# A change to a kernel

A Trainium2 kernel in raw Bass. Each change is traced through the code before it is run; then its result is given, and at the end why.

## The inputs

From the reference program:

~~~python
D_MODEL = 1024
BATCH = 1
SEQ = 512
DEPTH = 2
HEAD_DIM = 64
NSA_HEADS = 8
NSA_KV_HEADS = 2
NSA_WIDTH = NSA_HEADS * HEAD_DIM
NSA_KV_WIDTH = NSA_KV_HEADS * HEAD_DIM
CMP_BLOCK = 32
CMP_STRIDE = 16
CMP_HIDDEN = 256
SEL_BLOCK = 64
SEL_TOPK = 16
WINDOW = 512
NSA_Q_BLOCK = 64
DIFF_HEADS = 4
DIFF_QK_WIDTH = 2 * DIFF_HEADS * HEAD_DIM
DIFF_V_WIDTH = DIFF_HEADS * 2 * HEAD_DIM
DIFF_Q_BLOCK = 128
D_FF = -(-8 * D_MODEL // (3 * 256)) * 256
ROPE_THETA = 500000.0
ROPE_FRACTION = 4
ALPHA = (2 * DEPTH) ** 0.25
BETA = (8 * DEPTH) ** -0.25
EPS = 1e-5
NEG_INF = -1e30
FORCE_SCORE = 1e9
IN_SIZES = (NSA_WIDTH, NSA_KV_WIDTH, NSA_KV_WIDTH, NSA_KV_WIDTH, NSA_KV_WIDTH,
            NSA_KV_WIDTH, NSA_KV_WIDTH, NSA_HEADS * 3,
            DIFF_QK_WIDTH, DIFF_QK_WIDTH, DIFF_V_WIDTH, 2 * D_MODEL)
IN_COLS = sum(IN_SIZES)
kernel_name = "hybrid_nsa_diffattn_deepnorm_adaln"
_drawn_inputs = setup_inputs
def setup_inputs(seed: int = 0) -> dict:
    key = jax.random.key(seed)
    ks = jax.random.split(key, 24)
    nrm = lambda k, shape, s: jax.random.normal(k, shape, jnp.float32) * s
    L = DEPTH
    return {
        "x": nrm(ks[0], (BATCH, SEQ, D_MODEL), 1.0),
        "c": nrm(ks[1], (BATCH, D_MODEL), 1.0),
        "w_ada": nrm(ks[2], (L, D_MODEL, 6 * D_MODEL), 0.1 * D_MODEL ** -0.5),
        "b_ada": nrm(ks[3], (L, 6 * D_MODEL), 0.01),
        "w_in": nrm(ks[4], (L, D_MODEL, IN_COLS), D_MODEL ** -0.5),
        "cmp_pe_k": nrm(ks[5], (L, CMP_BLOCK, HEAD_DIM), 0.1),
        "cmp_w1_k": nrm(ks[6], (L, CMP_BLOCK * HEAD_DIM, CMP_HIDDEN), (CMP_BLOCK * HEAD_DIM) ** -0.5),
        "cmp_w2_k": nrm(ks[7], (L, CMP_HIDDEN, HEAD_DIM), CMP_HIDDEN ** -0.5),
        "cmp_pe_v": nrm(ks[8], (L, CMP_BLOCK, HEAD_DIM), 0.1),
        "cmp_w1_v": nrm(ks[9], (L, CMP_BLOCK * HEAD_DIM, CMP_HIDDEN), (CMP_BLOCK * HEAD_DIM) ** -0.5),
        "cmp_w2_v": nrm(ks[10], (L, CMP_HIDDEN, HEAD_DIM), CMP_HIDDEN ** -0.5),
        "diff_lambda": nrm(ks[11], (L, 4, HEAD_DIM), 0.1),
        "diff_norm_g": 1.0 + nrm(ks[12], (L, 2 * HEAD_DIM), 0.02),
        "w_branch_nsa": nrm(ks[13], (L, NSA_WIDTH, D_MODEL), BETA * NSA_WIDTH ** -0.5),
        "w_branch_diff": nrm(ks[14], (L, DIFF_V_WIDTH, D_MODEL), BETA * DIFF_V_WIDTH ** -0.5),
        "w_out": nrm(ks[15], (L, D_MODEL, D_MODEL), BETA * D_MODEL ** -0.5),
        "ln1_g": 1.0 + nrm(ks[16], (L, D_MODEL), 0.02),
        "ln1_b": nrm(ks[17], (L, D_MODEL), 0.01),
        "w_ffn_in": nrm(ks[18], (L, D_MODEL, 2 * D_FF), D_MODEL ** -0.5),
        "w_ffn_out": nrm(ks[19], (L, D_FF, D_MODEL), BETA * D_FF ** -0.5),
        "ln2_g": 1.0 + nrm(ks[20], (L, D_MODEL), 0.02),
        "ln2_b": nrm(ks[21], (L, D_MODEL), 0.01),
    }
def setup_inputs(seed=0):
    import zlib
    import numpy as np
    out = dict(_drawn_inputs(seed))
    spreads = {}
    factors = {'b_ada': 5.884,
     'cmp_pe_k': 8.0,
     'cmp_w1_k': 8.0,
     'cmp_w2_k': 7.938,
     'cmp_pe_v': 8.0,
     'cmp_w1_v': 3.2,
     'diff_lambda': 4.672,
     'diff_norm_g': 28.269,
     'ln1_b': 3.658,
     'ln2_b': 3.727}
    for name, (base, spread) in spreads.items():
        noise = np.random.default_rng([zlib.crc32(name.encode()), seed]).standard_normal(out[name].shape)
        drawn = base * np.exp(spread * noise) if base else spread * noise
        out[name] = __import__('jax').numpy.asarray(drawn.astype(out[name].dtype))
    for name, factor in factors.items():
        out[name] = (out[name] * factor).astype(out[name].dtype)
    return out
~~~

## The kernel

This version passes the check below. Parts that the changes do not touch are left out, as marked.

~~~python
import math
from contextlib import ExitStack
import numpy as np
import concourse.bass as bass
from concourse import mybir
D_MODEL, SEQ, DEPTH = 1024, 512, 2
HEAD_DIM, NSA_HEADS, DIFF_HEADS = 64, 8, 4
NSA_WIDTH, NSA_KV_WIDTH = 512, 128
CMP_BLOCK, CMP_STRIDE, CMP_HIDDEN = 32, 16, 256
D_FF = -(-8 * D_MODEL // (3 * 256)) * 256
ROPE_THETA, ROPE_FRACTION = 500000.0, 4
ALPHA = (2 * DEPTH) ** 0.25
# ... lines 13 to 17 left out
LAMBDA_INIT = [0.8 - 0.6 * math.exp(-0.3 * l) for l in range(DEPTH)]
P = 128
TT = SEQ // P
KD = D_MODEL // P
KF = D_FF // P
NC = (SEQ - CMP_BLOCK) // CMP_STRIDE + 1
NCP = 32
KJ = CMP_BLOCK * HEAD_DIM // P
V_ADA, V_LN1G, V_LN1B, V_LN2G, V_LN2B, V_NORM, V_PEK, V_PEV, V_ROWS = 0, 48, 56, 64, 72, 80, 81, 97, 113
C_COS, C_SIN, C_ID, C_ANY, C_LAM = 0, 512, 1024, 1152, 1154
C_MASKS = C_LAM + DEPTH
# ... lines 29 to 59 left out
NQ = 3
SLOT = KD * P
def ready_counts():
    total, out = [0] * NS, []
    for g in range(DEPTH * len(JOBS)):
# ... lines 65 to 71 left out
    return (f"fo{int(name[2:]) // FO_PARTS}" if name[:2] == "fo"
            else f"yd{name[2:]}" if name[:2] == "br" else name)
# ... lines 74 to 81 stand in the diff
        return (last - first) * (VSG_WIDTH if name in VSG else VD_WIDTH)
# ... lines 83 to 89 stand in the diff
        if reader(job) == name:
            nl, ni = divmod(l * len(SPLIT) + i + NQ - 1, len(SPLIT))
            if nl < DEPTH and SPLIT[ni] not in FIRST_SPLIT + FOURTH_SPLIT and (nl, SPLIT[ni]) not in FIRST_LAYER_SPLIT:
                out.append((nl, SPLIT[ni]))
    return out
RAW = ["ksl", "kwn"] + [f"{a}{i}" for a in ("kd", "qd") for i in range(4)]
ROPE = ["ksl", "kwn"] + [f"{a}{i}" for a in ("qn", "kd", "qd") for i in range(4)]
# ... lines 97 to 116 left out
ADA_GROUPS = [(0, j) for j in range(2, 6)] + [(l, j) for l in range(1, DEPTH) for j in range(6)]
# ... lines 118 to 123 left out
FIRST = ("kc", "vc", "ksl")
PAIRS = KD // 2
ROW_LOADS, VEC_LOADS = 8 * DEPTH, 4 * DEPTH
NA = 2
# ... lines 128 to 135 left out
def build(nc, x, w_ada, b_ada, c, w_in, pe_k, w1_k, w2_k, pe_v, w1_v, w2_v, lam, norm_g,
          w_bn, w_bd, w_o, ln1_g, ln1_b, w_f1, w_f2, ln2_g, ln2_b, consts, out):
    fp32, fp32r, bf16 = mybir.dt.float32, mybir.dt.float32r, mybir.dt.bfloat16
    ALU, ACT, AX = mybir.AluOpType, mybir.ActivationFunctionType, mybir.AxisListType
    ctx = ExitStack()
    with ctx:
        def sb(name, shape, dt=fp32):
            return ctx.enter_context(nc.sbuf_tensor(name, shape, dt))
        def sem(name):
            return ctx.enter_context(nc.semaphore(name))
# ... lines 146 to 152 left out
        def at(name, first, n, dt=fp32):
            return nc.alloc_sbuf_tensor_at(name, [P, n, SEQ], dt, offset=arena_at + 4 * SEQ * first)
# ... lines 155 to 180 left out
        u_hi = at("u_hi", 46, KD, fp32r)
        u_lo = at("u_lo", 46 + KD, KD, fp32r)
        mix_hi = at("mix_hi", 20, KD, fp32r)
        mix_lo = at("mix_lo", 20 + KD, KD, fp32r)
        squares_of = at("squares0", 20, KD), at("squares1", 46, KD)
# ... lines 186 to 192 stand in the diff
        ada_acc3 = at("ada_acc3", 44, 2)[:, :, :].rearrange("p a n -> p (a n)")
        ada_first = [at(f"ada_first{j}", first, KD) for j, first in enumerate((0, 8, 36, 16))]
        probs = probs_all[:, :, :].rearrange("p (r h) k -> p r h k", r=2)
        probsT = probsT_all[:, :, :].rearrange("p (r h) k -> p r h k", r=2)
        k_dup = k_dup_all[:, :, :].rearrange("p (b g) t -> p b g t", b=2)
        vd_tok = vd_all[:, :, :]
        v_tok = v_all[:, :, :].rearrange("p a (i n) -> p (a i) n", n=256)
        kc2 = kc2_all[:, :, :].rearrange("p (w g) t -> p w g t", w=2)
        flat = flat_all[:, :, :].rearrange("p (w a) (b n) -> p w (a b) n", w=2, n=2 * NCP)
# ... lines 202 to 206 left out
        lam_in = lam_in_all[:, 0, :].rearrange("p (l a d) -> p l a d", l=DEPTH, a=4)
# ... lines 208 to 216 left out
        raw = sb("raw", [P, 2, SEQ])
        t1 = sb("t1", [P, SEQ])[:, :]
# ... lines 219 to 221 left out
        v_cmp = sb("v_cmp", [P, 2, 256])
# ... lines 223 to 226 left out
        d_mix = sb("d_mix", [P, 2])
        d_sq = sb("d_sq", [P, TT * 4])
        sil = raw[:, :, :]
        cst = sb("cst", [P, C_MASKS])
        cos, sin, ident = cst[:, C_COS:C_COS + SEQ], cst[:, C_SIN:C_SIN + SEQ], cst[:, C_ID:C_ID + P]
        ident_b = sb("ident_b", [P, P], bf16)
        mask_b = sb("mask_b", [P, P + TT * P], bf16)
# ... lines 234 to 237 left out
        vec = sb("vec", [P, DEPTH, V_ROWS])
        lam_s = sb("lam_s", [P, DEPTH, 2])
        neg_lam = sb("neg_lam", [P, DEPTH])
        norm_s = sb("norm_s", [P, DEPTH])
        w2k = sb("w2k", [P, DEPTH, 2, 2, HEAD_DIM])
        w2v = sb("w2v", [P, DEPTH, 2, HEAD_DIM])
        c_silu = sb("c_silu", [P, KD])
        ada_acc = sb("ada_acc", [P, D_MODEL])
        ada = sb("ada", [P, DEPTH, 48])
        gate1 = sb("gate1", [P, DEPTH, 2, KD])
        mul_u = sb("mul_u", [P, 2, KD])
# ... lines 249 to 253 left out
        banks = ctx.enter_context(nc.psum_tensor("banks", [P, 8, SEQ], fp32))
# ... lines 255 to 259 left out
        rows_ps, cols_ps = banks[:, 6, :], banks[:, 7, :]
# ... lines 261 to 266 left out
        const_in = sem("const_in")
        x_in = [sem(f"x_in{j}") for j in range(PAIRS)]
        vec_in = sem("vec_in")
# ... lines 270 to 274 left out
        first_in = [sem(f"first_in{k}") for k in range(KD)]
        rows_summed = sem("rows_summed")
        rows_saved = sem("rows_saved")
        cols_turned = sem("cols_turned")
        pair_ready = sem("pair_ready")
        ada_ready = [sem(f"ada_ready{s}") for s in range(NA)]
        ada_added = sem("ada_added")
        ada_summed = sem("ada_summed")
        ada_saved = sem("ada_saved")
# ... lines 284 to 289 stand in the diff
        x_turned = sem("x_turned")
        x_saved = sem("x_saved")
# ... lines 292 to 305 left out
        u_high = sem("u_high")
        u_raw = sem("u_raw")
        mix_high = sem("mix_high")
        mix_ready = sem("mix_ready")
        merged_sum = sem("merged_sum")
        merged_high = sem("merged_high")
# ... lines 312 to 317 stand in the diff
        max_done = sem("max_done")
        exp_done = sem("exp_done")
# ... lines 320 to 386 left out
        def token_bank(i):
            return banks[:, 4 + i, :]
# ... lines 389 to 392 left out
        def cols(w, lo, hi):
            return w[:, lo:hi].rearrange("(k p) n -> p k n", p=P)
        def weights_in(eng, l, name):
            g = l * len(JOBS) + JOB_AT[name]
            eng.wait_ge(slot_ready[g % NS], READY[g])
# ... lines 398 to 404 stand in the diff
        def _(sp):
            def wait_read(l, name):
                sp.wait_ge(split_lo, split_job(l, name) + 1)
            def load_w1(l, n):
                if n == 0 and l == 0:
                    sp.wait_ge(x_turned, KD)
# ... lines 411 to 417 stand in the diff
                src = (w1_k, w1_v)[w][l, W1_ROWS * part:W1_ROWS * (part + 1), :]
                sp.dma_start(w1[:, w, 4 * part:4 * part + 4, :], src.rearrange("(j p) n -> p j n", p=P))\
                    .then_inc(w1_in, 16)
            def load(l, name):
# ... lines 422 to 426 left out
                if name in TOKEN_ROWS:
# ... lines 428 to 430 left out
                    for lo, hi in ([(IN_AT["vsl"], IN_AT["kwn"]), (IN_AT["vwn"], IN_AT["q_d"])] if name in VSG
                                   else [(IN_AT["v_d"], IN_AT["g_m"])]):
                        src = w_in[l, first * P:last * P, lo:hi].rearrange("(k p) n -> p k n", p=P)
                        sp.dma_start(dst[:, :, at:at + hi - lo], src).then_inc(slot_ready[s], 16)
# ... lines 435 to 451 left out
                for src in srcs:
                    n = src.shape[1]
                    dst = slot[:, k * P:(k + n) * P].rearrange("p (k n) -> p k n", n=P)
                    sp.dma_start(dst, src).then_inc(slot_ready[s], 16)
                    k += n
            def load_pair(j):
                part = slice(2 * P * j, 2 * P * (j + 1))
                sp.dma_start(x_tok[:, :, part], x[0, :, part].rearrange("(i p) n -> p i n", p=P)).then_inc(x_in[j], 16)
                for half in range(2):
                    rows = w_ada[0, 4 * P * half:4 * P * (half + 1), :]
                    for a in range(2):
                        src = rows[:, D_MODEL * a + 2 * P * j:D_MODEL * a + 2 * P * (j + 1)]
                        sp.dma_start(ada_first[j][:, 4 * half:4 * half + 4, 2 * P * a:2 * P * (a + 1)],
                                     src.rearrange("(k p) n -> p k n", p=P)).then_inc(first_in[2 * j + half], 16)
            sp.dma_start(c_rows[0:KD], c[0].rearrange("(k p) -> k p", p=P)).then_inc(c_loaded, 16)
            sp.dma_start(c_rows[KD:3 * KD], b_ada[0, 0:2 * D_MODEL].rearrange("(k p) -> k p", p=P)).then_inc(c_loaded, 16)
            sp.dma_start(cst[:, C_ID:C_MASKS], consts[:, C_ID:C_MASKS]).then_inc(ident_in, 16)
            load_pair(0)
            sp.wait_ge(first_in[0], 32)
            load(0, JOBS[0])
            load(0, JOBS[1])
            sp.wait_ge(first_in[1], 32)
            load_pair(1)
            load(0, JOBS[2])
            sp.wait_ge(first_in[2], 32)
            load_pair(2)
            sp.wait_ge(first_in[4], 32)
            load_pair(3)
            load(0, JOBS[3])
            sp.dma_start(cst[:, 0:C_ID], consts[:, 0:C_ID]).then_inc(const_in, 16)
            sp.dma_start(mask_in[:, :, :].rearrange("p a n -> p (a n)")[:, 0:P + TT * P],
                         consts[:, C_MASKS:C_COLS]).then_inc(const_in, 16)
# ... lines 484 to 489 left out
            for i in range(TT - 1):
                sp.wait_ge(out_dve, i + 1)
                sp.dma_start(out[0, i * P:(i + 1) * P, :], x_tok[:, i, :]).then_inc(stored, 16)
            for half in range(2):
                cut = slice(SEQ * half, SEQ * (half + 1))
                sp.wait_ge(out_dve, TT + half)
                sp.dma_start(out[0, (TT - 1) * P:TT * P, cut], x_tok[:, TT - 1, cut]).then_inc(stored, 16)
            sp.wait_ge(stored, 16 * (TT + 1))
        @block.gpsimd
        def _(pool):
            def load_slices(first, last):
                for n in range(first, last):
                    (l, j), k = ADA_GROUPS[n // KD], n % KD
                    if n >= NA:
                        pool.wait_ge(ada_added, n - NA + 1)
                    pool.dma_start(ada_ring[:, n % NA, :],
                                   w_ada[l, k * P:(k + 1) * P, j * D_MODEL:(j + 1) * D_MODEL])\
                        .then_inc(ada_ready[n % NA], 16)
            for l in range(DEPTH):
                for at, src in ((V_ADA, b_ada[l].rearrange("(m p) -> m p", p=P)),
                                (V_LN1G, ln1_g[l].rearrange("(m p) -> m p", p=P)),
                                (V_LN1B, ln1_b[l].rearrange("(m p) -> m p", p=P)),
                                (V_LN2G, ln2_g[l].rearrange("(m p) -> m p", p=P)),
                                (V_LN2B, ln2_b[l].rearrange("(m p) -> m p", p=P)),
                                (V_NORM, norm_g[l:l + 1, :]),
# ... lines 515 to 522 stand in the diff
        @block.scalar
        def _(act):
            count = [0]
            def link(ins):
                count[0] += 1
                ins.then_inc(act_chain, 1)
                act.wait_ge(act_chain, count[0])
            act.wait_ge(c_turned, 1)
# ... lines 531 to 547 stand in the diff
                        wait_tokens(act, ll, SPLIT[before])
                    elif part is None or part == FO_PARTS - 1:
                        wait_done(act, ll, reader(SPLIT[before]))
                    else:
                        act.wait_ge(part_read, (ll * KD + m) * (FO_PARTS - 1) + part + 1)
                nc.scalar.activation(split_slot(l, name)[0], src, ACT.Copy).then_inc(split_hi, 1)
            def prepare_behind(l, name):
                for job in prepared_at(l, name):
                    prepare(*job)
            def sub_layer_input(n, m, src, scale, bias):
                nc.scalar.activation(u_hi[:, m, :], src, ACT.Identity, bias=bias, scale=scale).then_inc(u_high, 1)
                if n * KD + m >= 2:
                    act.wait_ge(u_ready, n * KD + m - 1)
                nc.scalar.activation(raw[:, m % 2, :], src, ACT.Identity, bias=bias, scale=scale)\
                    .then_inc(u_raw, 1)
            for j in range(PAIRS):
                act.wait_ge(rows_summed, j + 1)
                nc.scalar.activation(first_rows, rows_ps, ACT.Copy).then_inc(rows_saved, 1)
                if j < 2:
                    prepare(0, ("kc", "ksl")[j])
# ... lines 568 to 577 stand in the diff
                wait_done(act, l, name)
                nc.scalar.activation(dst, bank_of(l, name), ACT.Copy, scale=scale)\
                    .then_inc(saved(l, name), 1)
            def save_raw(l, name, r, scale=1.0):
                prepare_behind(l, name)
                if r == 0:
                    act.wait_ge(u_ready, (2 * l + 1) * KD)
                elif r >= 2:
                    act.wait_ge(rope_done, l * 14 + ROPE.index(RAW[r - 2]) + 1)
                wait_done(act, l, name)
                nc.scalar.activation(raw[:, r % 2, :], bank_of(l, name), ACT.Copy, scale=scale)\
# ... lines 589 to 593 left out
            def layernorm(l, which):
# ... lines 595 to 611 left out
                nc.scalar.activation(ln_s[:, 2, :], ln_s[:, 2, :], ACT.Sqrt, bias=eps[:, :]).then_inc(std_ready, 1)
# ... lines 613 to 615 left out
                for m in range(0 if last else KD):
# ... lines 617 to 619 left out
                    sub_layer_input(n + 1, m, res[:, m, :], mul_u[:, w, m:m + 1], add_u[:, w, m:m + 1])
                if not last:
                    prepare(l + which, FOURTH_SPLIT[which])
            def residual(which, m):
                nc.scalar.activation(res[:, m, :], res[:, m, :], ACT.Identity, bias=add_r[:, which, m:m + 1],
                                     scale=mul_r[:, which, m:m + 1]).then_inc(res_ready, 1)
# ... lines 626 to 633 stand in the diff
                    nc.scalar.activation(kc2[0:64, 0, g, :], src, ACT.Copy)
# ... lines 635 to 643 stand in the diff
                    save_raw(l, name, r)
                if l == 0:
                    prepare(0, "vsg2")
                    prepare(0, "qn0")
                for name in VSG:
                    prepare_behind(l, name)
                for i in range(TT):
                    act.wait_ge(token_done, 2 * TT * l + i + 1)
                    nc.scalar.activation(gates[:, i, :, :].rearrange("p h b -> p (h b)"),
                                         token_bank(i)[:, 256:VSG_WIDTH], ACT.Copy)
                    nc.scalar.activation(v_tok[:, i, :], token_bank(i)[:, 0:256], ACT.Copy).then_inc(v_saved, 1)
                for i in range(4):
                    save(l, f"qn{i}", q_raw[:, i, :], HEAD_DIM ** -0.5)
                    if l:
                        residual(1, i)
                    if i == 1:
# ... lines 660 to 665 stand in the diff
                for r, name in enumerate(RAW[2:], 2):
                    save_raw(l, name, r, HEAD_DIM ** -0.5 if name[:2] == "qd" else 1.0)
                    if l and name[:2] == "kd":
# ... lines 669 to 674 stand in the diff
                        s = score_step(l, t)
                        N = (i + 1) * P
                        act.wait_ge(max_done, s + 1)
                        if kind == "cmp":
                            nc.scalar.activation(probs[:, s % 2, 0, 0:256], probs[:, s % 2, 0, 0:256],
                                                 ACT.Exp).then_inc(exp_done, 1)
# ... lines 681 to 713 left out
                nc.scalar.activation(d_sq[:, :], d_sq[:, :], ACT.Sqrt, bias=eps[:, :],
                                     scale=1.0 / (2 * HEAD_DIM)).then_inc(dstd_ready, 1)
# ... lines 716 to 719 left out
                def split_mixer(src, first):
                    for c in range(4):
                        nc.scalar.activation(mix_hi[:, first + c, :], src[:, c, :], ACT.Copy).then_inc(mix_high, 1)
# ... lines 723 to 745 left out
                for f in range(KF):
# ... lines 747 to 757 left out
                    nc.scalar.activation(h_hi[:, f, :], h_raw[:, f, :], ACT.Copy).then_inc(h_high, 1)
# ... lines 759 to 762 left out
        def _(dve):
            V = nc.vector
            count = [0]
            def link(ins):
                count[0] += 1
                ins.then_inc(dve_chain, 1)
                dve.wait_ge(dve_chain, count[0])
            def prepare(l, name):
                n = split_job(l, name)
                src = weights_in(dve, l, name)
                hi, lo = split_slot(l, name)
                dve.wait_ge(split_hi, n + 1)
                V.tensor_tensor(lo, src, hi.bitcast(fp32), ALU.subtract).then_inc(split_lo, 1)
            def prepare_behind(l, name):
                for job in prepared_at(l, name):
                    prepare(*job)
# ... lines 779 to 782 left out
            V.tensor_copy(vec[:, 0, 0:2 * KD], banks[:, 3, KD:3 * KD]).then_inc(vec_saved, 1)
# ... lines 784 to 787 left out
            def first_pair(j):
                at = ada[:, 0, 0:2 * KD].rearrange("p (a k) -> p a k", a=2)[:, :, 2 * j:2 * j + 2]
                bias = vec[:, 0, 0:2 * KD].rearrange("p (a k) -> p a k", a=2)[:, :, 2 * j:2 * j + 2]
# ... lines 791 to 794 left out
                V.tensor_scalar(mul_u[:, 0, 2 * j:2 * j + 2], ada[:, 0, KD + 2 * j:KD + 2 * j + 2], 1.0, None, ALU.add)\
                    .then_inc(pair_ready, 1)
            def add_ada(g, k):
                n = g * KD + k
                acc, w, c_k = ada_sum(g), ada_ring[:, n % NA, :], c_silu[:, k:k + 1]
                dve.wait_ge(ada_ready[n % NA], 16 * (n // NA + 1))
                if k == 0:
                    V.tensor_scalar(acc, w, c_k, None, ALU.mult).then_inc(ada_added, 1)
                else:
                    dve.wait_ge(ada_added, n)
                    V.scalar_tensor_tensor(acc, w, c_k, acc, ALU.mult, ALU.add).then_inc(ada_added, 1)
            def add_ada_ffn(n):
                add_ada(ADA_FFN + n // KD, n % KD)
            def save_ada(g):
# ... lines 809 to 819 left out
                V.memset(d_mix[:, 0:1], 0.0).then_inc(ada_saved, 1)
# ... lines 821 to 824 left out
            def fold(l, at_g, at_b, scale1, shift, to_u, to_r, signal):
# ... lines 826 to 831 left out
                V.memset(d_mix[:, 0:1], 0.0).then_inc(signal, 1)
            def rope(l, r, src, outs_of):
# ... lines 834 to 840 left out
                V.memset(d_mix[:, 1:2], 0.0).then_inc(rope_done, 1)
            def layernorm(l, which):
# ... lines 843 to 851 left out
                for m in range(KD):
# ... lines 853 to 858 left out
                    V.scalar_tensor_tensor(res[:, m, :], bank_of(l, names[m]), gate1[:, l, which, m:m + 1],
                                           res[:, m, :], ALU.mult, ALU.add).then_inc(saved(l, names[m]), 1)
# ... lines 861 to 878 left out
                    elif 2 <= m < KD - 1:
                        wait_saved(dve, l, names[m])
                        ins = V.tensor_tensor(t2, t2, res[:, m, :], ALU.add)
# ... lines 882 to 901 left out
                V.tensor_tensor(var_s, square_col, square_s, ALU.subtract).then_inc(var_ready, 1)
                dve.wait_ge(std_ready, n + 1)
                V.reciprocal(rstd_s, var_s).then_inc(rstd_saved, 1)
                for m in range(KD + 1):
                    if m < KD:
# ... lines 907 to 911 left out
                        V.tensor_tensor(res[:, m, :], res[:, m, :], rstd_ps, ALU.mult).then_inc(normed, 1)
# ... lines 913 to 917 left out
            def prepare_half(l, name, half):
                n, part = split_job(l, name), slice(half * SLOT // 2, (half + 1) * SLOT // 2)
                src = weights_in(dve, l, name)
                hi, lo = split_slot(l, name)
# ... lines 922 to 924 left out
            def normalize_out(n, mean_s, square_s, var_s, rstd_s):
# ... lines 926 to 939 left out
                V.tensor_tensor(var_s, out_var, square_s, ALU.subtract).then_inc(var_ready, 1)
# ... lines 941 to 953 left out
            def sub_layer_low(n, m):
                dve.wait_ge(u_high, n * KD + m + 1)
                dve.wait_ge(u_raw, n * KD + m + 1)
                V.tensor_tensor(u_lo[:, m, :], raw[:, m % 2, :], u_hi[:, m, :].bitcast(fp32), ALU.subtract)\
                    .then_inc(u_ready, 1)
            for j in range(PAIRS):
                save_x(2 * j)
                save_x(2 * j + 1)
# ... lines 962 to 990 stand in the diff
                V.tensor_tensor(mix_lo[:, k, :], src, mix_hi[:, k, :].bitcast(fp32), ALU.subtract)\
                    .then_inc(mix_ready, 1)
            def merged_low(l, m):
                dve.wait_ge(merged_high, l * KD + m + 1)
# ... lines 995 to 1041 stand in the diff
                    rope(l, 2 + i, q_raw[:, i, :], [(q_rot[:, i, :], slice(0, P))])
                    if l == 0:
                        add_ada(0, i)
                def save_hidden():
# ... lines 1046 to 1048 left out
                    for m in range(2):
                        last = V.tensor_copy(
                            hid_rep[:, m],
                            src[:, m, 1, :].rearrange("p (g n) -> p g n", g=2).unsqueeze(2)
                            .to_broadcast([P, 2, 4, NCP]))
# ... lines 1054 to 1059 stand in the diff
                            last = V.tensor_copy(
                                v_cmp[32 * r:32 * r + 32, g, 64 * r:64 * r + 64],
                                bank_of(l, "kv2")[32 * r:32 * r + 32, 64 + 64 * g:128 + 64 * g])
                    last.then_inc(saved(l, "kv2"), 1)
                for a, first, dst in (("kd", 6, kdT), ("qd", 10, qdT)):
                    for i in range(4):
                        prepare_behind(l, f"{a}{i}")
                        wait_saved(dve, l, f"{a}{i}")
                        rope(l, first + i, raw[:, RAW.index(f"{a}{i}") % 2, :], [(dst[:, i, :], slice(0, P))])
# ... lines 1069 to 1082 left out
                def mix(t):
                    if t:
# ... lines 1085 to 1088 left out
                        if kind == "cmp":
# ... lines 1090 to 1096 left out
                            V.tensor_tensor(p_all, p_all, coef[:, 0, :].unsqueeze(2).to_broadcast([P, 8, NCP]),
                                            ALU.mult).then_inc(mix_done, 1)
# ... lines 1099 to 1122 left out
                def maximum(t):
                    if t < STEPS:
# ... lines 1125 to 1142 left out
                        else:
                            V.tensor_reduce(neg_max[:, s % 2, 0:2 * E].rearrange("p (h e) -> p h e", h=2),
                                            scores[:, 0:2, 0:E * N].rearrange("p h (e n) -> p h e n", e=E),
                                            AX.X, ALU.max, negate=True).then_inc(max_done, 1)
# ... lines 1147 to 1157 left out
                def save_diff(i):
# ... lines 1159 to 1162 left out
                    link(V.tensor_tensor(od, diff_ps.rearrange("p (h e) -> p h e", h=4),
                                         d_rs[:, 0, :].unsqueeze(2).to_broadcast([P, 4, P]), ALU.mult))
                    V.memset(d_mix[:, 1:2], 0.0).then_inc(out_saved, 1)
                def square_diff(i):
                    sq, od = t2.rearrange("p (h e) -> p h e", h=4), q_raw[:, :, i * P:(i + 1) * P]
                    link(V.tensor_tensor(sq, od, od, ALU.mult))
                    ins = V.tensor_reduce(d_sq[:, 4 * i:4 * i + 4], sq, AX.X, ALU.add)
                    if i == TT - 1:
                        ins.then_inc(dsq_ready, 1)
                    else:
                        link(ins)
                for t in range(STEPS):
# ... lines 1175 to 1180 stand in the diff
                    if SEQUENCE[t][0] and SEQUENCE[t][1] == DIFF_SAVE:
                        save_diff(SEQUENCE[t][0] - 1)
                    elif SEQUENCE[t][0] and SEQUENCE[t][1] == DIFF_SQUARE:
# ... lines 1184 to 1193 left out
                for i in range(TT):
                    od = q_raw[:, :, i * P:(i + 1) * P]
                    V.tensor_tensor(od, od, d_sq[:, 4 * i:4 * i + 4].unsqueeze(2).to_broadcast([P, 4, P]),
                                    ALU.mult).then_inc(dnorm_ready, 1)
# ... lines 1198 to 1201 left out
                for i in range(TT):
                    dve.wait_ge(turn_done, turn_step(l, STEPS + i) + 1)
                    V.tensor_scalar(q_raw[:, :, i * P:(i + 1) * P],
                                    turned[:, i % 2, :].rearrange("p (h t) -> p h t", h=4),
                                    norm_s[:, l:l + 1], None, ALU.mult).then_inc(turn_dve, 1)
# ... lines 1207 to 1211 left out
                for m in range(KD):
# ... lines 1213 to 1217 left out
                    V.tensor_tensor(t1, bank_of(l, f"yn{m}"), gm(m), ALU.mult).then_inc(saved(l, f"yn{m}"), 1)
# ... lines 1219 to 1223 left out
                    V.tensor_tensor(merged_raw[:, m, :], t1, t2, ALU.add).then_inc(merged_sum, 1)
# ... lines 1225 to 1232 left out
                for f in range(KF + 1):
# ... lines 1234 to 1243 left out
                    if f:
                        dve.wait_ge(h_high, l * KF + f)
                        V.tensor_tensor(h_lo[:, f - 1, :], h_raw[:, f - 1, :],
                                        h_hi[:, f - 1, :].bitcast(fp32), ALU.subtract).then_inc(h_ready, 1)
# ... lines 1248 to 1252 left out
        def _(pe):
            M = nc.tensor.matmul
# ... lines 1255 to 1260 left out
            def turn_x(k):
                pe.wait_ge(x_in[k // 2], 16)
                if k >= 3:
                    pe.wait_ge(u_ready, k - 2)
                elif k == 1:
                    pe.wait_ge(vec_saved, 1)
                for i in range(TT):
                    last = nc.tensor.transpose(banks[:, 2 + k % 3, i * P:(i + 1) * P],
                                               x_tok[:, i, k * P:(k + 1) * P], ident)
                last.then_inc(x_turned, 1)
            def sum_rows(j, half):
                pe.wait_ge(first_in[2 * j + half], 32)
                if j and not half:
                    pe.wait_ge(rows_saved, j)
                for g in range(4):
                    k = 4 * half + g
                    last = M(rows_ps[32 * g:32 * g + 32, :], c_pad[:, k, :], ada_first[j][:, k, :],
                             start=half == 0, stop=half == 1)
                if half:
                    last.then_inc(rows_summed, 1)
            def turn_columns(j):
                pe.wait_ge(rows_saved, j + 1)
                for m in range(4):
                    last = nc.tensor.transpose(cols_ps[:, P * m:P * (m + 1)], first_rows[:, P * m:P * (m + 1)], ident)
                last.then_inc(cols_turned, 1)
            def first_products(name, k):
                pe.wait_ge(u_ready, k + 1)
                if k == 0:
                    take_split(0, name)
                last = product(bank_of(0, name), split_slot(0, name), (u_hi, u_lo), k, k, k == 0, k == KD - 1)
                if k == KD - 1:
                    done(0, name, last)
            pe.wait_ge(c_loaded, 32)
            nc.tensor.transpose(banks[:, 3, 0:3 * KD], c_rows, ident[0:3 * KD, 0:3 * KD]).then_inc(c_turned, 1)
# ... lines 1295 to 1327 left out
            def block_mean(l, which):
                wait_saved(pe, l, ("wo0", "fo0")[which])
                M(shift_ps, ones[:, :], res[:, 0, :], start=True, stop=True).then_inc(shift_done, 1)
# ... lines 1331 to 1341 left out
            def project_first(l, names, src, high, ready, count):
                out = [take_bank(l, name) for name in names]
                sh, sl = src
                for k in range(KD):
                    block = slice(k * P, (k + 1) * P)
                    pe.wait_ge(high, count + k + 1)
                    if k == KD - 1:
                        for j, (name, bank) in enumerate(zip(names, out)):
# ... lines 1350 to 1352 left out
                            if j == 0:
                                pe.wait_ge(ready, count + k + 1)
# ... lines 1355 to 1511 left out
            def mean_and_variance(l, which):
# ... lines 1513 to 1567 left out
                nc.tensor.transpose(mean_turned, ln_rows[:, 0, :], ident).then_inc(mean_col_turned, 1)
                pe.wait_ge(square_rows_saved, n + 1)
                nc.tensor.transpose(square_turned, ln_rows[:, 1, :], ident).then_inc(square_col_turned, 1)
                pe.wait_ge(mean_saved, n + 1)
                spread(mean_ps, 0).then_inc(mean_spread, 1)
                keep_busy(2)
# ... lines 1574 to 1598 stand in the diff
                if l:
                    project_first(l, FIRST, (u_hi, u_lo), u_high, u_ready, 2 * l * KD)
                project(l, "kwn")
                wait_saved(pe, l, "ksl")
# ... lines 1603 to 1606 left out
                for name in [f"{a}{i}" for a in ("kd", "qd") for i in range(4)]:
                    project(l, name)
                    if name == "kd0":
                        turn_hidden(l)
                    elif name == "kd1":
# ... lines 1612 to 1617 stand in the diff
                for t in range(STEPS + 2):
                    if t < STEPS:
# ... lines 1620 to 1727 left out
~~~

## The check

Each version is built for the chip and then run in the instruction-level simulator with its race detector on. The run must end, and the outputs must be finite and agree with the reference within bounds. A version can fail by a data race, a semaphore race, a deadlock, NaN or inf, wrong values, a read of memory that it has not written, or a refusal by the build. The simulator fills memory that was never written with NaN and refuses most reads of bytes that still belong to an earlier tile.

## Change 1, to the kernel above

~~~diff
--- before.py
+++ after.py
@@ -74,8 +74,8 @@
 def blocks_of(name):
     part = int(name[2:]) % FO_PARTS if name[:2] == "fo" else None
     return KD if part is None else FO_AT[part + 1] - FO_AT[part]
-def is_fourth(l, name):
-    return name == FOURTH_SPLIT[0] or (name == FOURTH_SPLIT[1] and l > 0)
+def is_fourth(name):
+    return name in FOURTH_SPLIT
 def width_of(name):
     if name in TOKEN_ROWS:
         first, last = TOKEN_ROWS[name]
@@ -83,7 +83,7 @@
     return blocks_of(name) * P
 FIRST_SPLIT = ("fa1", "ksl")
 FOURTH_SPLIT = ("fb1", "kwn")
-FIRST_LAYER_SPLIT = [(0, name) for name in ("kwn", "vsg0", "vsg1", "vsg2", "qn0")]
+FIRST_LAYER_SPLIT = [(0, name) for name in ("kwn", "vsg0", "vsg1", "vsg2", "qn0")] + [(1, "vsg0")]
 def prepared_at(l, name):
     out = []
     for i, job in enumerate(SPLIT):
@@ -186,7 +186,7 @@
         x_all = at("x_tok", 28, KD)
         mask_in = at("mask_in", 24, 2)
         vec_in_all = at("vec_rows", 26, 1)
-        lam_in_all = at("lam_in", 27, 1)
+        lam_in_all = at("lam_in", 15, 1)
         out_add_all = at("out_add", 54, 2)
         out_mul_all = at("out_mul", 56, 2)
         c_in_all = at("c_in", 44, 1)
@@ -284,6 +284,9 @@
         setup_done = sem("setup_done")
         vec_turned = sem("vec_turned")
         vec_saved = sem("vec_saved")
+        vec_ready = sem("vec_ready")
+        v_clear = sem("v_clear")
+        k_spread = sem("k_spread")
         c_ready = sem("c_ready")
         lam_summed = sem("lam_summed")
         lam_exp = sem("lam_exp")
@@ -312,6 +315,7 @@
         h_high = sem("h_high")
         h_ready = sem("h_ready")
         kc2_ready = sem("kc2_ready")
+        vc2_ready = sem("vc2_ready")
         flat_ready = sem("flat_ready")
         rope_done = sem("rope_done")
         scored = sem("scored")
@@ -398,7 +402,7 @@
             return ring[:, g % NS, 0:width_of(name)]
         def split_slot(l, name):
             n, size = split_job(l, name), width_of(name)
-            if is_fourth(l, name):
+            if is_fourth(name):
                 return fourth_hi[:, 0:size], fourth_lo[:, 0:size]
             return w_hi[:, n % NQ, 0:size], w_lo[:, n % NQ, 0:size]
         @block.sync
@@ -411,7 +415,6 @@
                     sp.wait_ge(rows_summed, PAIRS)
                     sp.wait_ge(vec_turned, DEPTH)
                     sp.wait_ge(setup_done, 1)
-                    sp.wait_ge(lam_summed, 1)
                 elif n == 0:
                     wait_done(sp, l - 1, f"fo{KD - 1}")
                 w, part = n % 2, n // 2
@@ -515,8 +518,43 @@
                                 (V_PEK, pe_k[l].rearrange("(j c) d -> j (c d)", c=2)),
                                 (V_PEV, pe_v[l].rearrange("(j c) d -> j (c d)", c=2))):
                     pool.dma_start(vec_rows[at:at + src.shape[0], l, :], src).then_inc(rows_in, 16)
+            def load_small():
+                for l in range(DEPTH):
+                    pool.dma_start(lam_in[:, l], lam[l].partition_broadcast(P)).then_inc(vec_in, 16)
+                    for d in range(2):
+                        pool.dma_start(w2k[:, l, :, d, :], w2_k[l].rearrange("(m p) d -> p m d", p=P))\
+                            .then_inc(vec_in, 16)
+                    pool.dma_start(w2v[:, l], w2_v[l].rearrange("(m p) d -> p m d", p=P)).then_inc(vec_in, 16)
+            def build_flat(l, w):
+                at = (V_PEK, V_PEV)[w]
+                nc.gpsimd.memset(flat[:, w].rearrange("p j (g n) -> p j g n", g=2)[:, :, :, NC:NCP], 0.0)
+                for g in range(2):
+                    for hi in range(2):
+                        src = kc2[:, w, g, 16 * hi:16 * hi + 16 * NC]\
+                            .rearrange("p (n j) -> p j n", j=16)[:, 0:16:2, :]
+                        pe = vec[:, l, at + 8 * hi:at + 8 * hi + 8].unsqueeze(2).to_broadcast([P, 8, NC])
+                        last = nc.gpsimd.tensor_tensor(flat[:, w, 8 * hi:8 * hi + 8, NCP * g:NCP * g + NC],
+                                                       src, pe, ALU.add)
+                last.then_inc(flat_ready, 1)
+            def build_flats(l):
+                pool.wait_ge(vec_ready, l + 1)
+                pool.wait_ge(vc2_ready, l + 1)
+                build_flat(l, 1)
+                pool.wait_ge(kc2_ready, l + 1)
+                build_flat(l, 0)
+            nc.gpsimd.memset(v_cmp[:, :, :], 0.0).then_inc(v_clear, 1)
+            pool.wait_ge(rows_summed, 2)
+            pool.wait_ge(first_in[2 * PAIRS - 1], 32)
+            load_small()
+            pool.wait_ge(const_in, 32)
+            nc.gpsimd.tensor_copy(ident_b[:, :], ident)
+            nc.gpsimd.tensor_copy(mask_b[:, :], mask_in[:, :, :].rearrange("p a n -> p (a n)")[:, 0:P + TT * P])\
+                .then_inc(setup_done, 1)
             pool.wait_ge(part1, 1)
-            load_slices(0, len(ADA_GROUPS) * KD)
+            load_slices(0, NA)
+            build_flats(0)
+            load_slices(NA, len(ADA_GROUPS) * KD)
+            build_flats(1)
             wait_done(pool, DEPTH - 1, f"fb{KF - 1}")
             pool.dma_start(out_mul, ln2_g[DEPTH - 1].partition_broadcast(P)).then_inc(norm_in, 16)
             pool.dma_start(out_add, ln2_b[DEPTH - 1].partition_broadcast(P)).then_inc(norm_in, 16)
@@ -531,17 +569,10 @@
             nc.scalar.activation(c_silu[:, :], banks[:, 3, 0:KD], ACT.Silu)
             act.wait_ge(pad_clear, 1)
             nc.scalar.activation(c_pad[:, :, 0], banks[:, 3, 0:KD], ACT.Silu).then_inc(c_ready, 1)
-            def load_small():
-                for l in range(DEPTH):
-                    act.dma_start(lam_in[:, l], lam[l].partition_broadcast(P)).then_inc(vec_in, 16)
-                    for d in range(2):
-                        act.dma_start(w2k[:, l, :, d, :], w2_k[l].rearrange("(m p) d -> p m d", p=P))\
-                            .then_inc(vec_in, 16)
-                    act.dma_start(w2v[:, l], w2_v[l].rearrange("(m p) d -> p m d", p=P)).then_inc(vec_in, 16)
             def prepare(l, name):
                 n = split_job(l, name)
                 src = weights_in(act, l, name)
-                if n >= NQ and not is_fourth(l, name):
+                if n >= NQ and not is_fourth(name):
                     ll, before = divmod(n - NQ, len(SPLIT))
                     m, part = divmod(int(SPLIT[before][2:]), FO_PARTS) if SPLIT[before][:2] == "fo" else (0, None)
                     if SPLIT[before] in TOKEN_ROWS:
@@ -568,10 +599,10 @@
                 act.wait_ge(pair_ready, j + 1)
                 for k in (2 * j, 2 * j + 1):
                     act.wait_ge(x_saved, k + 1)
-                    sub_layer_input(0, k, banks[:, 2 + k % 3, :], mul_u[:, 0, k:k + 1], ada[:, 0, k:k + 1])
+                    nc.scalar.activation(u_hi[:, k, :], banks[:, 2 + k % 3, :], ACT.Identity,
+                                         bias=ada[:, 0, k:k + 1], scale=mul_u[:, 0, k:k + 1]).then_inc(u_high, 1)
                 if j == 0:
                     prepare(0, "vc")
-                    load_small()
             prepare(0, "kwn")
             def save(l, name, dst, scale=1.0):
                 prepare_behind(l, name)
@@ -626,8 +657,7 @@
             for l in range(DEPTH):
                 wait_done(act, l, "kc")
                 nc.scalar.activation(cmp_raw[:, 0, :], bank_of(l, "kc"), ACT.Copy).then_inc(saved(l, "kc"), 1)
-                if l == 0:
-                    prepare(0, "vsg0")
+                prepare(l, "vsg0")
                 wait_saved(act, l, "kc")
                 for g in range(2):
                     src = cmp_raw[64 * g:64 * g + 64, 0, :]
@@ -635,9 +665,6 @@
                     last = nc.scalar.activation(kc2[64:128, 0, g, 0:SEQ - 1], src[:, 1:SEQ], ACT.Copy)
                 last.then_inc(kc2_ready, 1)
                 prepare_behind(l, "vc")
-                if l == 0:
-                    act.wait_ge(lam_summed, 1)
-                    nc.scalar.activation(lam_s[:, :, :], lam_s[:, :, :], ACT.Exp).then_inc(lam_exp, 1)
                 for r, name in enumerate(RAW[:2]):
                     if l == 0 and name == "kwn":
                         prepare(0, "vsg1")
@@ -660,6 +687,13 @@
                         act.wait_ge(v_saved, TT * (l + 1))
                         nc.scalar.activation(gates[:, :, :, :], gates[:, :, :, :], ACT.Sigmoid)\
                             .then_inc(gates_ready, 1)
+                    elif i >= 2:
+                        r = i - 2
+                        act.wait_ge(rope_done, 14 * l + r + 1)
+                        for g in range(2):
+                            last = nc.scalar.activation(k_dup[64 - 64 * g:128 - 64 * g, r, g, :],
+                                                        k_dup[64 * g:64 * g + 64, r, g, :], ACT.Copy)
+                        last.then_inc(k_spread, 1)
                 wait_done(act, l, "hid")
                 nc.scalar.activation(hid_tok, bank_of(l, "hid")[:, 0:CMP_HIDDEN], ACT.Gelu_apprx_tanh)\
                     .then_inc(saved(l, "hid"), 1)
@@ -669,6 +703,9 @@
                         residual(1, r + 2)
                 for name in VD:
                     prepare_behind(l, name)
+                if l == 0:
+                    act.wait_ge(lam_summed, 1)
+                    nc.scalar.activation(lam_s[:, :, :], lam_s[:, :, :], ACT.Exp).then_inc(lam_exp, 1)
                 for t in range(STEPS + 1):
                     if t < STEPS:
                         i, j, kind, parts = SEQUENCE[t]
@@ -962,29 +999,32 @@
                 first_pair(j)
                 if j < 2:
                     prepare(0, ("kc", "ksl")[j])
-                sub_layer_low(0, 2 * j)
-                sub_layer_low(0, 2 * j + 1)
+                dve.wait_ge(pair_ready, j + 1)
+                for k in (2 * j, 2 * j + 1):
+                    V.tensor_scalar(raw[:, k % 2, :], banks[:, 2 + k % 3, :], mul_u[:, 0, k:k + 1],
+                                    ada[:, 0, k:k + 1], ALU.mult, ALU.add).then_inc(u_raw, 1)
+                    sub_layer_low(0, k)
                 if j == 0:
                     prepare(0, "vc")
             prepare(0, "kwn")
-            V.memset(v_cmp[:, :, :], 0.0)
-            prepare(0, "vsg0")
             V.memset(d_mix[:, 0:1], 0.0).then_inc(part1, 1)
             for l in range(DEPTH):
                 dve.wait_ge(vec_turned, l + 1)
                 link(V.tensor_copy(vec[:, l, :], banks[:, 2 + l, 0:V_ROWS]))
                 V.tensor_scalar(norm_s[:, l:l + 1], vec[:, l, V_NORM:V_NORM + 1],
-                                1.0 - LAMBDA_INIT[l], None, ALU.mult)
+                                1.0 - LAMBDA_INIT[l], None, ALU.mult).then_inc(vec_ready, 1)
+            def sum_lambda():
+                dve.wait_ge(vec_in, 16 * VEC_LOADS)
+                lam_v = lam_in.rearrange("p l (a b) d -> p l a b d", b=2)
+                for l in range(DEPTH):
+                    link(V.tensor_tensor(lam_v[:, l, :, 0, :], lam_v[:, l, :, 0, :], lam_v[:, l, :, 1, :], ALU.mult))
+                    link(V.tensor_reduce(lam_s[:, l, :], lam_v[:, l, :, 0, :], AX.X, ALU.add))
+                V.memset(d_mix[:, 0:1], 0.0).then_inc(lam_summed, 1)
+            def spread_lambda():
+                dve.wait_ge(lam_exp, 1)
+                link(V.tensor_tensor(neg_lam[:, :], lam_s[:, :, 1], lam_s[:, :, 0], ALU.subtract))
+                link(V.tensor_tensor(neg_lam[:, :], neg_lam[:, :], cst[:, C_LAM:C_LAM + DEPTH], ALU.subtract))
             dve.wait_ge(const_in, 32)
-            V.tensor_copy(ident_b[:, :], ident)
-            V.tensor_copy(mask_b[:, :], mask_in[:, :, :].rearrange("p a n -> p (a n)")[:, 0:P + TT * P])\
-                .then_inc(setup_done, 1)
-            dve.wait_ge(vec_in, 16 * VEC_LOADS)
-            lam_v = lam_in.rearrange("p l (a b) d -> p l a b d", b=2)
-            for l in range(DEPTH):
-                link(V.tensor_tensor(lam_v[:, l, :, 0, :], lam_v[:, l, :, 0, :], lam_v[:, l, :, 1, :], ALU.mult))
-                link(V.tensor_reduce(lam_s[:, l, :], lam_v[:, l, :, 0, :], AX.X, ALU.add))
-            V.memset(t1[:, 0:1], 0.0).then_inc(lam_summed, 1)
             def mix_low(l, k):
                 dve.wait_ge(mix_high, l * KD + k + 1)
                 src = q_rot[:, k, :] if k < 4 else q_raw[:, k - 4, :]
@@ -995,47 +1035,29 @@
                 V.tensor_tensor(merged_lo[:, m, :], merged_raw[:, m, :], merged_hi[:, m, :].bitcast(fp32),
                                 ALU.subtract).then_inc(merged, 1)
             for l in range(DEPTH):
-                def build_flat(w):
-                    at = (V_PEK, V_PEV)[w]
-                    V.memset(flat[:, w].rearrange("p j (g n) -> p j g n", g=2)[:, :, :, NC:NCP], 0.0)
-                    for g in range(2):
-                        for hi in range(2):
-                            src = kc2[:, w, g, 16 * hi:16 * hi + 16 * NC]\
-                                .rearrange("p (n j) -> p j n", j=16)[:, 0:16:2, :]
-                            pe = vec[:, l, at + 8 * hi:at + 8 * hi + 8].unsqueeze(2).to_broadcast([P, 8, NC])
-                            last = V.tensor_tensor(flat[:, w, 8 * hi:8 * hi + 8, NCP * g:NCP * g + NC],
-                                                   src, pe, ALU.add)
-                    last.then_inc(flat_ready, 1)
                 wait_done(dve, l, "vc")
                 V.tensor_copy(cmp_raw[:, 1, :], bank_of(l, "vc")).then_inc(saved(l, "vc"), 1)
-                prepare_behind(l, "vc")
+                prepare(l, "vsg0")
                 wait_saved(dve, l, "vc")
                 for g in range(2):
                     src = cmp_raw[64 * g:64 * g + 64, 1, :]
                     V.tensor_copy(kc2[0:64, 1, g, :], src)
                     last = V.tensor_copy(kc2[64:128, 1, g, 0:SEQ - 1], src[:, 1:SEQ])
-                link(last)
-                build_flat(1)
+                last.then_inc(vc2_ready, 1)
                 if l == 0:
                     prepare(0, "vsg1")
-                dve.wait_ge(kc2_ready, l + 1)
-                build_flat(0)
-                if l == 0:
                     prepare(0, "vsg2")
-                if l == 0:
-                    dve.wait_ge(lam_exp, 1)
-                    link(V.tensor_tensor(neg_lam[:, :], lam_s[:, :, 1], lam_s[:, :, 0], ALU.subtract))
-                    link(V.tensor_tensor(neg_lam[:, :], neg_lam[:, :], cst[:, C_LAM:C_LAM + DEPTH], ALU.subtract))
                 for r, name in enumerate(("ksl", "kwn")):
                     prepare_behind(l, name)
                     if l == 0 and name == "kwn":
                         prepare(0, "qn0")
                     wait_saved(dve, l, name)
                     rope(l, r, raw[:, r % 2, :],
-                         [(k_dup[64 * h:64 * h + 64, r, g, :], slice(64 * g, 64 * g + 64))
-                          for g in range(2) for h in range(2)])
+                         [(k_dup[64 * g:64 * g + 64, r, g, :], slice(64 * g, 64 * g + 64)) for g in range(2)])
                 for name in VSG:
                     prepare_behind(l, name)
+                if l == 0:
+                    sum_lambda()
                 for i in range(4):
                     prepare_behind(l, f"qn{i}")
                     wait_saved(dve, l, f"qn{i}")
@@ -1054,6 +1076,8 @@
                     last.then_inc(saved(l, "hidT"), 1)
                 def save_compressed():
                     wait_done(dve, l, "kv2")
+                    if l == 0:
+                        dve.wait_ge(v_clear, 1)
                     V.tensor_copy(k_cmpT[:, :], bank_of(l, "kv2")[:, 0:2 * NCP])
                     for g in range(2):
                         for r in range(4):
@@ -1175,6 +1199,8 @@
                     mix(t)
                     maximum(t)
                     copy_turned(t)
+                    if l == 0 and t == 2:
+                        spread_lambda()
                     for m, k in (gate_units(t - 2) if t >= 2 else ()):
                         if k == 0:
                             prepare_behind(l, f"gm{m}")
@@ -1574,25 +1600,50 @@
                 pe.wait_ge(rstd_saved, n + 1)
                 spread(rstd_ps, 3).then_inc(rstd_spread, 1)
                 keep_busy(7)
-            for j in range(PAIRS):
-                turn_x(2 * j)
-                if j != 1:
-                    sum_rows(j, 0)
-                for name in FIRST[:2] if j else ():
-                    first_products(name, 2 * j - 2)
-                if j == 1:
-                    sum_rows(j, 0)
-                turn_x(2 * j + 1)
-                sum_rows(j, 1)
-                if j:
-                    first_products(FIRST[0], 2 * j - 1)
-                turn_columns(j)
-                if j:
-                    first_products(FIRST[1], 2 * j - 1)
-                for k in {2: range(4), 3: (4, 5)}.get(j, ()):
-                    first_products(FIRST[2], k)
+            def keep_warm(j, count):
+                pe.wait_ge(pair_ready, j + 1)
+                for n in range(count):
+                    M(cols_ps, u_hi[:, 0, 0:P], u_hi[:, 1, :], start=True, stop=True)
+            turn_x(0)
+            sum_rows(0, 0)
+            turn_x(1)
+            sum_rows(0, 1)
+            turn_columns(0)
+            turn_x(2)
+            first_products("kc", 0)
+            first_products("kc", 1)
+            sum_rows(1, 0)
+            turn_x(3)
+            first_products("vc", 0)
+            sum_rows(1, 1)
+            first_products("vc", 1)
+            turn_columns(1)
+            keep_warm(1, 4)
+            turn_x(4)
+            first_products("ksl", 0)
+            first_products("ksl", 1)
+            first_products("kc", 2)
+            first_products("vc", 2)
+            sum_rows(2, 0)
+            turn_x(5)
+            first_products("ksl", 2)
+            first_products("kc", 3)
+            sum_rows(2, 1)
+            first_products("vc", 3)
+            turn_columns(2)
+            first_products("ksl", 3)
+            turn_x(6)
+            first_products("kc", 4)
+            sum_rows(3, 0)
+            turn_x(7)
+            first_products("vc", 4)
+            sum_rows(3, 1)
+            first_products("ksl", 4)
+            turn_columns(3)
             for name in FIRST:
-                for k in (KD - 2, KD - 1):
+                first_products(name, 5)
+            for k in (KD - 2, KD - 1):
+                for name in FIRST:
                     first_products(name, k)
             turn_vectors()
             for l in range(DEPTH):
@@ -1612,6 +1663,7 @@
                         compressed(l)
                 tokens(l, VD, VD_WIDTH)
                 pe.wait_ge(rope_done, 14 * (l + 1))
+                pe.wait_ge(k_spread, 2 * (l + 1))
                 wait_saved(pe, l, "kv2")
                 pe.wait_ge(ada_saved, 1 if l == 0 else len(ADA_GROUPS))
                 pe.wait_ge(setup_done, 1)
~~~

### Trace

1. Hunks in order.
- `is_fourth` drops `l`: `kwn` uses `fourth_hi/lo` in layer 0 too. `FIRST_LAYER_SPLIT` gains `(1, "vsg0")`.
- `lam_in` moves from arena row 27 to 15.
- New semaphores `vec_ready`, `v_clear`, `k_spread`, `vc2_ready`.
- `load_w1` loses its `lam_summed` wait.
- Pool gains `load_small`, `build_flat(s)`, the `v_cmp` memset, the `ident_b` and `mask_b` copies (`setup_done`); `load_slices` is split.
- Act: the first-pair loop writes only `u_hi`; `prepare(l, "vsg0")` in both layers; the `lam_s` Exp moves later; new `k_dup` half copies (`k_spread`).
- Dve: writes `raw` from `banks[:, 2 + k % 3, :]` (`u_raw`); `vec_ready`, `vc2_ready`, `sum_lambda`, `spread_lambda`; rope writes one half of `k_dup`; `v_clear` wait.
- Pe: explicit first-phase order, `keep_warm` (reads `u_hi`, writes `cols_ps`, bank 7), `k_spread` wait.

2. PSUM banks 2 to 4 in the first-pair loop. Before the change the vector engine read the bank in `save_x` (body left out; act waits `x_saved >= k + 1`), then the scalar engine read it twice. Now the readers for block k are:
- act: waits `pair_ready >= j + 1`, `x_saved >= k + 1`, then `activation(u_hi[:, k, :], banks[:, 2 + k % 3, :], ...)`, increments `u_high`;
- dve: waits `pair_ready >= j + 1`, then `V.tensor_scalar(raw[:, k % 2, :], banks[:, 2 + k % 3, :], ...)`, increments `u_raw`.

Trip j = 0, k = 0, bank 2: dve issues `save_x(0)`, `save_x(1)`, `first_pair(0)` (`pair_ready` becomes 1), `prepare(0, "kc")`, then the read of bank 2. Act reaches its read after `pair_ready >= 1`, `x_saved >= 1`. Is act's read ordered before dve's? Dve's only wait on act in between is `split_hi >= n + 1` for `kc`, and act issues `prepare(0, "kc")` before its bank read, so that increment does not cover the read. `dve.wait_ge(u_high, ...)` sits in `sub_layer_low(0, k)`, after the `tensor_scalar`. Is dve's read ordered before act's? Act does not wait on `u_raw` or `u_ready` here. Both reads are released by `pair_ready = 1` and cover all 128 partitions of bank 2.

3. k = 1, bank 3: dve has passed `u_high >= 1` (act's k = 0 done). Act's k = 1 read needs only `x_saved >= 2`, met before `pair_ready = 1`. Again unordered. Middle trip j = 2: k = 4, bank 3, and k = 5, bank 4, both behind `pair_ready >= 3` only. Last trip j = 3: banks 2 and 3, same pattern. The Trainium skill, "PSUM — Partial Sum Buffer", states that two different engines on one bank and quadrant at once raise a collision error, a scalar read against a vector read included, and that colliding readers get wrong data. All eight k are unordered bank conflicts.

4. Bank reuse: `turn_x(k)` waits `u_ready >= k - 2`; for k = 3 that is `sub_layer_low(0, 0)`, which waited `u_high >= 1` and `u_raw >= 1`, so both readers of bank 2 are finished before the overwrite. `raw[:, 0, :]` is rewritten at k = 2 by dve; its reader `sub_layer_low(0, 0)` is also dve, and no wait on `u_ready >= 1` precedes the write unless `first_pair(1)` or `save_x` imply it (lines left out). `u_raw` still totals 8 for n = 0, matching `n * KD + m + 1`.

5. `keep_warm(1, 4)`. It follows `turn_columns(1)` and waits `pair_ready >= 2`. The increment comes from `first_pair(1)`, whose read of `cols_ps` is in lines left out. Operands `u_hi[:, 0, 0:P]` and `u_hi[:, 1, :]` are fp32r in SBUF, written by act; pe passed `u_ready >= 2` in `first_products("kc", 1)`, so both are written. Output is [128, 512] fp32, one bank. `turn_columns(2)` then rewrites all four 128-column parts of bank 7.

6. Pe order against waits. `first_products("kc", 1)` needs `u_ready >= 2`, which depends on `turn_columns(0)`, already issued. `turn_x(4)` needs `u_ready >= 2`, `turn_x(7)` needs 5, given by pair 2 after `turn_columns(2)`. `first_products("ksl", 0)` takes the `ksl` split, prepared at j = 1 after `rows_summed >= 2`, issued earlier. Each of `kc`, `vc`, `ksl` runs k = 0 to 7 in rising order, one `start` at k = 0. The act `prepare(0, "kwn")` no longer waits for slot `n - NQ`; the address of `fourth_hi` is left out, so an overlap with `ada_first` cannot be tested.

7. `lam_in` at row 15. `ada_first[1]` starts at 8 and spans rows 8 to 15, so row 15 is its k = 7 slice. It is read by `sum_rows(1, 1)`, whose last matmul increments `rows_summed` to 2; pool waits `rows_summed >= 2` before `load_small`. Closed for that tenant. The later tenant of row 15 is left out; `sum_lambda` now reads it only after the `VSG` prepares of layer 0. `vec_in` receives 2 × (1 + 2 + 1) = 8 DMAs, 128, equal to `16 * VEC_LOADS`. With `lam_in` out of row 27, the dropped `lam_summed` wait no longer guards row 27.

8. Pool operands. `ident`, `mask_in`, `kc2`, `vec`, `flat`, `v_cmp` are all SBUF. `mask_in` is covered by `const_in >= 32`. `ident` arrives on `ident_in`; pool does not wait on it, but `rows_summed >= 2` follows `turn_columns(0)` and the pe transposes that use `ident`, with pe's own wait left out. `vec_ready >= l + 1` follows the linked `vec` copy. `build_flat`'s memset writes columns 31 and 63, the adds write 0 to 30 and 32 to 62, disjoint. `flat_ready` still rises for w = 1, then w = 0, and hangs on the last add only; each core handles its own 16 partitions.

9. Pool cycle? `load_slices(0, 2)` has no waits. `build_flats(0)` needs `vc2_ready` and `kc2_ready`, both raised before `add_ada(0, i)` on dve. `load_slices(2, 80)` ends with n = 79 waiting `ada_added >= 78`; `build_flats(1)` needs those sums in layer 0, and pe's `ada_saved >= len(ADA_GROUPS)` in layer 1 comes after the flats. Where the last `add_ada_ffn` calls stand is left out. `part1` now rises before the `vsg0` prepare, only earlier.

10. `k_dup`. Rope writes partitions 64g to 64g + 63 for group g; act waits `rope_done >= 14 * l + r + 1` (1, 2; then 15, 16) and copies to the other half, starts 0 and 64. Two increments a layer match `k_spread >= 2 * (l + 1)`. `neg_lam` is written at t = 2 after `lam_exp`; its first reader in `mix` is left out.

11. Weighing. The scalar and vector reads of banks 2 to 4 have no ordering on any of eight trips, and the first comes at k = 0, ahead of every other moved piece. The open points of steps 4, 6, 7, 9 and 10 come later and rest on unseen lines. The forecast is a PSUM bank conflict, reported as a data race.

Verdict before the run: it fails with a data race (chance of passing: 30 in 100).

### Result

The version failed with a data race.

~~~text
PsumBankConflict: PSUM bank conflict (core 0): Activation READ(banks) and the earlier DVE READ(banks) both use PSUM bank 2, partitions 0-31, and nothing orders them: the earlier instruction is DVE instruction #11 and engine Activation is only synchronized with DVE instructions through #9.
Prior Instruction I-2968 : DVE TensorScalarPtr wait:S[pair_ready]>=1 out=[dt.float32@raw_set:[[1024, 128], [1, 512]]] in=[dt.float32@banks_set+1024:[[4096, 128], [1, 512]], dt.float32@mul_u_set:[[16, 128], [1, 1]], dt.float32@ada_set:[[96, 128], [1, 1]]] op0=AluOpType.mult reverse0=False op1=AluOpType.add reverse1=False apply_transpose=False is_tensor_scalar_addr=False is_scalar_tensor_tensor=False is_tensor_tensor_scan=False negate_second_output=False  update:S[u_raw]++1
Current Instruction I-901 : ACT Activation wait:S[x_saved]>=1 out=[dt.float32r@u_hi_75_set:[[4096, 128], [1, 512]]] in=[dt.float32@banks_set+1024:[[4096, 128], [1, 512]], dt.float32@ada_set:[[96, 128], [1, 1]], dt.float32@mul_u_set:[[16, 128], [1, 1]], 0] func=ActivationFunctionType.Identity  update:S[u_high]++1
~~~

## Why change 1 failed

Another version passed the same check. Against the failing version:

~~~diff
--- before.py
+++ after.py
@@ -599,6 +599,8 @@
                 act.wait_ge(pair_ready, j + 1)
                 for k in (2 * j, 2 * j + 1):
                     act.wait_ge(x_saved, k + 1)
+                    if k % 2:
+                        act.wait_ge(u_raw, k)
                     nc.scalar.activation(u_hi[:, k, :], banks[:, 2 + k % 3, :], ACT.Identity,
                                          bias=ada[:, 0, k:k + 1], scale=mul_u[:, 0, k:k + 1]).then_inc(u_high, 1)
                 if j == 0:
@@ -1000,10 +1002,14 @@
                 if j < 2:
                     prepare(0, ("kc", "ksl")[j])
                 dve.wait_ge(pair_ready, j + 1)
-                for k in (2 * j, 2 * j + 1):
+                for k in (2 * j + 1, 2 * j):
+                    if k == 2 * j:
+                        dve.wait_ge(u_high, k + 1)
                     V.tensor_scalar(raw[:, k % 2, :], banks[:, 2 + k % 3, :], mul_u[:, 0, k:k + 1],
                                     ada[:, 0, k:k + 1], ALU.mult, ALU.add).then_inc(u_raw, 1)
-                    sub_layer_low(0, k)
+                dve.wait_ge(u_raw, 2 * j + 2)
+                sub_layer_low(0, 2 * j)
+                sub_layer_low(0, 2 * j + 1)
                 if j == 0:
                     prepare(0, "vc")
             prepare(0, "kwn")
~~~

The change moved the write of `raw` to the vector engine, so two engines now read `banks[:, 2 + k % 3, :]`. For k = 0, I-2968 (`V.tensor_scalar(raw[:, k % 2, :], ...)`) waits only `pair_ready>=1`. I-901 (the `u_hi` activation) waits `pair_ready` and `x_saved>=1`, both raised by vector instructions before that read, so the scalar engine is synchronized through #9 while the read is #11. `dve.wait_ge(u_high, ...)` comes only afterwards, in `sub_layer_low`. In the original kernel both reads were scalar, behind `x_saved`.

The rule, in the message and in the Trainium skill, "PSUM — Partial Sum Buffer": two engines must not use one bank and quadrant at once, read against read included. The skill states that the chip raises a collision error and readers mostly get wrong data, so a chip would be harmed whenever the reads overlap (not run).

The repair staggers the engines. The vector engine reads the odd block first, then waits `u_high >= k + 1` before the even one. The scalar engine reads the even block, then waits `u_raw >= k`: for k = 2j + 1 that count arrives with the vector read of the odd block. Each bank's two reads are ordered, a real cure. `dve.wait_ge(u_raw, 2 * j + 2)` keeps `sub_layer_low` correct under the swapped order.

The trace in hindsight. The forecast was right. Step 2 decided it: it named both reads of bank 2 at k = 0, released by `pair_ready = 1`, exactly the pair in the message. Step 11 overstates one clause: the conflict is not shown to come "ahead of every other moved piece", since the moved `v_cmp` memset on the Pool engine has no wait printed before it. The forecast does not depend on that clause. Recounted: banks 3, 4 for j = 2, banks 2, 3 for j = 3, `vec_in` 128. Steps 4 to 10 rested in part on left-out lines. The `kwn` slot, row 15, `build_flats`, `keep_warm` and `neg_lam` stand unchanged in the passing version, so the simulator does not object to them. Step 4's doubt about rewriting `raw` is not settled directly, since the repair reorders that loop.

To carry over. When a change moves one of several reads of a PSUM bank to another engine, check that a semaphore orders the two engines' reads of each bank; a shared wait on the producer releases both at once, and read against read collides.
